# A change to a kernel

A Trainium2 kernel in raw Bass for eight cores. Each change is traced through the code before it is run; then its result is given, and at the end why.

## The inputs

From the reference program:

~~~python
D_MODEL = 1024
BATCH = 1
SEQ = 16384
DEPTH = 1
DEC_BATCH = 8
DEC_SEQ = 32
PAST_LEN = 4096
CHUNK = 64
MIX_WIDTH = D_MODEL
CONV_WIDTH = MIX_WIDTH // 2
CONV_HEADS = 8
CONV_K = 3
CONV_HIST = CONV_K - 1
POOL_WIDTH = MIX_WIDTH - CONV_WIDTH
POOL_WINDOWS = (2, 4, 8, 16)
POOL_GROUPS = len(POOL_WINDOWS)
POOL_GROUP = POOL_WIDTH // POOL_GROUPS
POOL_HIST = max(POOL_WINDOWS) - 1
IN_COLS = 3 * CONV_WIDTH + POOL_WIDTH
D_FF = 4 * D_MODEL
PLE_DIM = 256
EPS = 1e-6
kernel_name = "hybrid_conv_pool_streaming_encoder_step"
def setup_inputs(seed: int = 0) -> dict:
    key = jax.random.key(seed)
    ks = jax.random.split(key, 24)
    f32 = jnp.float32
    nrm = lambda k, s, sc: jax.random.normal(k, s, f32) * sc
    gain = lambda k, s: 1.0 + 0.05 * jax.random.normal(k, s, f32)
    return {
        "x_prompt": nrm(ks[0], (BATCH, SEQ, D_MODEL), 1.0),
        "x_sample": nrm(ks[1], (DEC_BATCH, DEC_SEQ, D_MODEL), 1.0),
        "state_conv": nrm(ks[2], (DEPTH, DEC_BATCH, CONV_HIST, CONV_WIDTH), 1.0),
        "state_pool": nrm(ks[3], (DEPTH, DEC_BATCH, POOL_HIST, POOL_WIDTH), 1.0),
        "p_prompt": nrm(ks[4], (DEPTH, BATCH, SEQ, PLE_DIM), 1.0),
        "p_sample": nrm(ks[5], (DEPTH, DEC_BATCH, DEC_SEQ, PLE_DIM), 1.0),
        "g_mix": gain(ks[6], (DEPTH, D_MODEL)),
        "w_in": nrm(ks[7], (DEPTH, D_MODEL, IN_COLS), D_MODEL ** -0.5),
        "w_conv": nrm(ks[8], (DEPTH, CONV_K, CONV_WIDTH), CONV_K ** -0.5),
        "w_pool": nrm(ks[9], (DEPTH, POOL_GROUPS, POOL_GROUP, POOL_GROUP), POOL_GROUP ** -0.5),
        "pool_scale": gain(ks[10], (DEPTH, POOL_WIDTH)),
        "w_out": nrm(ks[11], (DEPTH, MIX_WIDTH, D_MODEL), MIX_WIDTH ** -0.5),
        "g_mlp": gain(ks[12], (DEPTH, D_MODEL)),
        "w_up": nrm(ks[13], (DEPTH, D_MODEL, D_FF), D_MODEL ** -0.5),
        "w_down": nrm(ks[14], (DEPTH, D_FF, D_MODEL), D_FF ** -0.5),
        "g_ple": gain(ks[15], (DEPTH, D_MODEL)),
        "w_ple": nrm(ks[16], (DEPTH, PLE_DIM, D_MODEL), PLE_DIM ** -0.5),
        "w_ple_gate": nrm(ks[17], (DEPTH, D_MODEL, D_MODEL), D_MODEL ** -0.5),
        "g_final": gain(ks[18], (D_MODEL,)),
    }
~~~

## The kernel

This version passes the check below. Parts that the changes do not touch are left out, as marked.

~~~python
import numpy as np
import concourse.bass as bass
import concourse.mybir as mybir
from concourse.bass_utils import run_bass_kernel_spmd
F32 = mybir.dt.float32
BF16 = mybir.dt.bfloat16
AF = mybir.ActivationFunctionType
ALU = mybir.AluOpType
NCORES = 8
D = 1024
KD = 8
NPT = 2048
NSAMP = 32
NTOK = NPT + NSAMP
NHALO = 16
NT = 5
TN = NTOK // NT
TW0 = TN + NHALO
LASTP = TN - NSAMP
DFF = 4096
NB = 8
FB = DFF // NB
EPS = 1e-6
WINDOWS = (2, 4, 8, 16)
ARENA_BYTES = 212736
ZORDER = [("u", 0), ("u", 1), ("u", 2), ("u", 3), ("v", 0), ("v", 1), ("c", 0), ("c", 1), ("b", 0), ("b", 1),
          ("v", 2), ("v", 3), ("c", 2), ("c", 3), ("b", 2), ("b", 3)]
ZBASE = {"b": 0, "c": 512, "v": 1024, "u": 1536}
CHUNK_COLS = tuple(ZBASE[kind] + 128 * c for kind, c in ZORDER[::2])
CHUNK_OF = {zc: (i // 2, i % 2) for i, zc in enumerate(ZORDER)}
NCST = 16 + 64 + 68 + 32
# ... lines 32 to 34 left out
class Prog:
    ENGS = ("pe", "act", "dve", "pool", "sp")
    def __init__(self, nc):
        self.nc = nc
        self.nodes = []
        self.wr = {}
        self.rd = {}
        self.where = {}
        self.near = {}
        self._cms = []
        self.esem = {e: self._new_sem("s_" + e) for e in ("pe", "act", "dve", "pool")}
    def _new_sem(self, name):
        cm = self.nc.semaphore(name)
        h = cm.__enter__()
        self._cms.append(cm)
        return h
    def close(self):
        for cm in reversed(self._cms):
            cm.__exit__(None, None, None)
    def place(self, key, off, nbytes):
        lo, hi = off, off + nbytes
        mine = []
        for k, (a, b) in self.where.items():
            if a < hi and lo < b:
                mine.append(k)
                self.near[k].append(key)
        assert key not in self.where, key
        self.where[key] = (lo, hi)
        self.near[key] = mine
    def _note(self, engs, fns, cost, reads, writes):
        n = Node()
        n.i, n.engs, n.fns, n.cost = len(self.nodes), engs, fns, cost
        n.preds, n.succs, n.dma, n.flight, n.sem, n.table, n.store = set(), [], False, 0.0, None, None, False
# ... lines 68 to 82 left out
        return n
    def op(self, engs, fns, cost, reads=(), writes=(), table=None):
        if not isinstance(engs, tuple):
            engs = (engs,)
        if not isinstance(fns, (list, tuple)):
            fns = [fns]
        n = self._note(engs, list(fns), cost if isinstance(cost, tuple) else (cost,) * len(engs), reads, writes)
        n.table = table
        return n
    def dma(self, queue, fn, kb, reads=(), writes=(), store=False, after=()):
        n = self._note((queue,), [fn], (0.7,), reads, writes)
        n.preds.update(after)
        n.dma, n.flight, n.store = True, kb / 330.0, store
        n.sem = self._new_sem("d%d" % n.i)
        return n
    def schedule(self):
        nodes = self.nodes
        for n in nodes:
            n.preds = sorted(n.preds, key=lambda m: m.i)
            for m in n.preds:
                m.succs.append(n)
        at, t = {}, 10.0
        for n in nodes:
            if n.engs == ("pe",):
                t += n.cost[0]
                at[n.i] = t
        self.landing = {}
        for _ in range(5):
            self._pass(at, t)
            at = {n.i: self.est[n.i][1] for n in nodes if n.engs == ("pe",)}
            t = max(at.values())
            self._wires()
    def _wires(self):
# ... lines 116 to 120 left out
        while queue:
# ... lines 122 to 125 left out
            for q in active:
                left[q] -= dt / len(active)
                if left[q] < 1e-6:
# ... lines 129 to 132 left out
                    else:
                        del queue[q]
    def _pass(self, at, t):
        nodes = self.nodes
        for n in reversed(nodes):
# ... lines 138 to 149 left out
        place = {q: 0 for q in fixed}
# ... lines 151 to 157 left out
        wire, table = 0.0, None
# ... lines 159 to 208 left out
    def emit(self, block):
# ... lines 210 to 217 left out
        def run(e):
            def body(h):
                seen = {}
                for n in self.order[e]:
# ... lines 222 to 233 left out
                    for f in n.fns:
                        last = f(h)
                    last.then_inc(n.sem, 16 if n.dma else 1)
                if e == "sp":
                    for n in self.nodes:
# ... lines 239 to 246 left out
class Bump:
    def __init__(self, base, limit):
        self.p = base
        self.limit = limit
    def take(self, nbytes):
        nbytes = (nbytes + 63) // 64 * 64
        o = self.p
        self.p += nbytes
        assert self.p <= self.limit, ("SBUF arena overflow", self.p, self.limit)
        return o
def c_act(n):
    return 0.12 + 0.00094 * n
def c_dve(n):
    return 0.15 + 0.00105 * n
def c_acts(n):
    return 0.20 + 0.00097 * n
def c_dves(n):
    return 0.20 + 0.0014 * n
def c_dve2(n):
    return 0.15 + 0.0014 * n
def c_pool(n):
    return 0.12 + 0.0022 * n
def c_pools(n):
    return 0.10 + 0.00105 * n
def c_pe(n):
    return 0.0025 + n / 2400.0
def build_program(debug=False):
    nc = bass.Bass("TRN2", target_bir_lowering=False)
    def din(name, shape):
        return nc.dram_tensor(name, list(shape), F32, kind="ExternalInput").ap()
    def dout(name, shape):
        return nc.dram_tensor(name, list(shape), F32, kind="ExternalOutput").ap()
# ... lines 279 to 284 left out
    w_pool = din("w_pool", (128, 512))
    yt = dout("yt", (NT, 128, KD * TN))
    st_p = dout("st_p", (128, 68)); st_s = dout("st_s", (128, 68))
    arena_cm = nc.sbuf_tensor("arena", [128, ARENA_BYTES // 4], F32)
    arena = arena_cm.__enter__()
    ps_cms = [nc.psum_tensor("ps%d" % i, [128, 512], F32) for i in range(8)]
    PS = [cm.__enter__() for cm in ps_cms]
    pg = Prog(nc)
    def vf32(off, n):
        return arena[:, off // 4: off // 4 + n]
    def vbf(off, n):
        return arena[:, off // 4: off // 4 + n // 2].bitcast(BF16)
    ACCB = 6
    bankrot, kept = [0], {ACCB, ACCB + 1}
    def nextbank():
        while bankrot[0] % 8 in kept:
            bankrot[0] += 1
        b = bankrot[0] % 8
        bankrot[0] += 1
        return b
    per = Bump(0, ARENA_BYTES)
    W = [TW0] + [TN] * (NT - 1)
    X = []
    for t in range(NT):
        o = per.take(KD * W[t] * 4)
        X.append(vf32(o, KD * W[t]).rearrange("p (k n) -> p k n", k=KD))
        for k in range(KD):
            pg.place(("x", t, k), o + k * W[t] * 4, W[t] * 4)
    HBUF, H_o = [], []
    for i in range(3):
        H_o.append(per.take(KD * TW0 * 2))
    o = per.take(NCST * 4); cst = vf32(o, NCST); pg.place(("cst",), o, NCST * 4)
    ccol = cst[:, 0:16]
    invc = cst[:, 16:80].rearrange("p (g n) -> p g n", g=4)
    sthist = cst[:, 80:148].rearrange("p (c n) -> p c n", c=4)
    gcol = cst[:, 148:180].rearrange("p (g k) -> p g k", g=4)
    o = per.take(512); ones = vf32(o, 128); pg.place(("ones",), o, 512)
    o = per.take(64); epsb = vf32(o, 16); pg.place(("epsb",), o, 64)
    o = per.take(KD * TW0 * 4); SQA = vf32(o, KD * TW0)
    SQ = SQA.rearrange("p (k n) -> p k n", k=KD)
    for q in range(4):
        pg.place(("sq", 0, q), o + q * 2 * TW0 * 4, 2 * TW0 * 4)
    for k in range(KD):
        pg.place(("sqk", k), o + k * TW0 * 4, TW0 * 4)
    RT = []
    for i in range(4):
        o = per.take(TW0 * 4); RT.append(vf32(o, TW0)); pg.place(("rt", i), o, TW0 * 4)
    RM = []
    for t in range(NT):
        o = per.take(TN * 4); RM.append(vf32(o, TN)); pg.place(("rm", t), o, TN * 4)
    wout_o = per.take(16384)
    wout = vbf(wout_o, 8192).rearrange("p (h k n) -> p h k n", h=2, k=KD)
    for h in range(2):
        pg.place(("wout", h), wout_o + h * 8192, 8192)
    win_o = per.take(32768)
    win = vbf(win_o, 16384).rearrange("p (h k n) -> p h k n", h=8, k=KD)
    for h in range(8):
        pg.place(("win", h), win_o + h * 4096, 4096)
    R0 = per.p
    r = Bump(R0, ARENA_BYTES)
    MIX = []
    mix_o = r.p
    for w in range(2):
        o = r.take(KD * TN * 2)
        MIX.append(vbf(o, KD * TN).rearrange("p (k n) -> p k n", k=KD))
        for k in range(KD):
            pg.place(("mix", w, k), o + k * TN * 2, TN * 2)
    o = r.take(1024); wpl = vbf(o, 512).rearrange("p (g n) -> p g n", g=4); pg.place(("wpl",), o, 1024)
    class Ctx:
        pass
    def make_ctx(tag, n):
# ... lines 356 to 359 left out
        def piece(name, k, size, dt=4):
            o = c.off[name] = r.take(k * size * dt)
            for i in range(k):
                pg.place((name, tag, i), o + i * size * dt, size * dt)
            v = vf32(o, k * size) if dt == 4 else vbf(o, k * size)
            return v.rearrange("p (k n) -> p k n", k=k)
        c.U = piece("U", 4, n + 15)
# ... lines 367 to 369 left out
        c.S = piece("S", 2, n + 15)
        c.dT = piece("dT", 4, n, 2)
        c.so = vf32(so_o, 68).rearrange("p (c n) -> p c n", c=4); pg.place(("so", tag), so_o, 272)
        return c
    so_o = r.take(68 * 4)
    CP = make_ctx("p", TN)
    CS = make_ctx("s", NSAMP)
    up_o = [win_o, win_o + 16384]
    UPB = [vbf(q, 4096).rearrange("p (k n) -> p k n", k=KD) for q in up_o]
    DNB = [vbf(q + 8192, 4096).rearrange("p (k n) -> p k n", k=4) for q in up_o]
# ... lines 380 to 382 left out
    wgate = vbf(wout_o, 8192).rearrange("p (k n) -> p k n", k=KD); pg.place(("wgate",), wout_o, 16384)
    FT, TMP = [], []
    NFT, NTMP = 4, 6
# ... lines 386 to 401 left out
    PT = []
    for s in range(2):
        o = q.take(2 * TN * 2); PT.append(vbf(o, 2 * TN).rearrange("p (k n) -> p k n", k=2)); pg.place(("pT", s), o, 2 * TN * 2)
    HA = (0, 1, 0, 1, 0)
    HB = (2, 1, 0, 3, 4)
    def xs(t, k, full=False):
        return X[t][:, k, :] if full or t else X[0][:, k, NHALO:TW0]
    def hs(t, k):
        return HBUF[HB[t]][:, k, 0:TN]
    rtrot = [0]
    class Norm:
        def __init__(self, t, stage):
            self.t, self.g, self.full = t, stage, stage == 0
            self.n = W[t] if self.full else TN
        def xg(self):
            t, g, n = self.t, self.g, self.n
            i = (HA if self.full else HB)[t]
            for k in range(KD):
                pg.op("act", lambda e, k=k: e.activation(out=HBUF[i][:, k, 0:n], in_=xs(t, k, self.full), func=AF.Copy,
                                                         scale=gcol[:, g, k:k + 1]),
                      c_acts(n), reads=[("x", t, k), ("cst",)], writes=[("H", i, k)])
        def slot(self):
            if self.g == 1:
                return RM[self.t], ("rm", self.t)
            i = rtrot[0] % 4
            rtrot[0] += 1
            return RT[i][:, 0:self.n], ("rt", i)
        def first(self):
            n = self.n
            self.rt, self.rk = self.slot()
            for q in range(4):
                key, k = ("sq", 0, q), 2 * q
                def square(e, k=k):
                    if e is nc.vector:
                        return e.tensor_tensor(out=SQ[:, k:k + 2, 0:n], in0=X[0][:, k:k + 2, :], in1=X[0][:, k:k + 2, :], op=ALU.mult)
                    return e.activation(out=SQ[:, k:k + 2, 0:n], in_=X[0][:, k:k + 2, :], func=AF.Square)
                pg.op(("act", "dve"), square, (c_act(2 * n), c_dves(2 * n)), reads=[("x", 0, k), ("x", 0, k + 1)], writes=[key])
                pg.op("dve", lambda e, k=k: e.tensor_tensor(out=SQ[:, k, 0:n], in0=SQ[:, k, 0:n], in1=SQ[:, k + 1, 0:n], op=ALU.add),
                      c_dves(n), reads=[key], writes=[key])
        def quarter(self, b, q):
            n = self.n
            pg.op("pe", lambda e: e.matmul(PS[b][:, 0:n], lhsT=ones, rhs=SQ[:, 2 * q, 0:n], start=(q == 0), stop=(q == 3)), 4 * c_pe(n),
                  reads=[("ones",), ("sq", 0, q)], writes=[("ps", b)])
        def pre(self):
            t, n = self.t, self.n
            self.rt, self.rk = self.slot()
            self.src, self.sk = self.rt, self.rk
            adders = "pool" if self.full else ("pool", "dve")
            cost = lambda m: c_pool(m) if self.full else (c_pool(m), c_dves(m))
            xv = X[t] if self.full or t else X[0][:, :, NHALO:TW0]
            for h in range(2):
                base, keys = 4 * h * TW0, [("sq", 0, 2 * h), ("sq", 0, 2 * h + 1)]
                pg.op("act", lambda e, h=h, base=base: e.activation(out=SQA[:, base:base + 4 * n].rearrange("p (k n) -> p k n", k=4),
                                                                    in_=xv[:, 4 * h:4 * h + 4, :], func=AF.Square),
                      c_act(4 * n), reads=[("x", t, 4 * h + i) for i in range(4)], writes=keys)
                for m in (2 * n, n):
                    pg.op(adders, lambda e, m=m, base=base: e.tensor_tensor(out=SQA[:, base:base + m], in0=SQA[:, base:base + m],
                                                                            in1=SQA[:, base + m:base + 2 * m], op=ALU.add),
                          cost(m), reads=keys, writes=keys)
            pg.op(adders, lambda e: e.tensor_tensor(out=self.rt, in0=SQA[:, 0:n], in1=SQA[:, 4 * TW0:4 * TW0 + n], op=ALU.add),
                  cost(n), reads=[("sq", 0, q) for q in range(4)], writes=[self.rk])
        def late(self, last=True):
            top = 3 if last else 5
            t, n, b = self.t, self.n, nextbank()
            rt, rk = self.rt, self.rk = self.slot()
            ri = rk[1]
            at = lambda k: SQA[:, k * TW0:k * TW0 + n]
            for k in range(KD):
                def square(e, k=k):
                    if e is nc.scalar:
                        return e.activation(out=at(k), in_=xs(t, k), func=AF.Square)
                    return e.tensor_tensor(out=at(k), in0=xs(t, k), in1=xs(t, k), op=ALU.mult)
                pg.op(("act", "dve", "pool"), square, (c_act(n), c_dves(n), c_pool(n)), reads=[("x", t, k)], writes=[("sqk", k)])
                if 1 <= k <= top:
                    pg.op("dve", lambda e, k=k: e.tensor_tensor(out=at(0), in0=at(0), in1=at(k), op=ALU.add), c_dves(n),
                          reads=[("sqk", 0), ("sqk", k)], writes=[("sqk", 0)])
            ks = (0,) + tuple(range(top + 1, KD))
            for i, k in enumerate(ks):
                pg.op("pe", lambda e, i=i, k=k: e.matmul(PS[b][:, 0:n], lhsT=ones, rhs=at(k), start=(i == 0), stop=(i == len(ks) - 1)), 4 * c_pe(n),
                      reads=[("ones",), ("sqk", k)], writes=[("ps", b)])
            pg.op("act", lambda e: e.activation(out=rt[:, 0:1], in_=epsb[:, 0:1], func=AF.Sqrt), 0.2,
                  reads=[("tmp", i) for i in range(NTMP)], writes=[rk], table="sqrt")
            self.root(b, 1 if last else 2)
            if not last:
                pg.op("act", lambda e: e.activation(out=RT[(ri + 1) % 4][:, 0:1], in_=epsb[:, 0:1], func=AF.Sigmoid), 0.2,
                      reads=[("ps", b)], writes=[("rt", (ri + 1) % 4)], table="sigmoid")
        def root(self, b, parts):
            n, rt, rk = self.n, self.rt, self.rk
            pg.op("act", lambda e: e.activation(out=rt, in_=PS[b][:, 0:n], func=AF.Sqrt, bias=epsb[:, 0:1], scale=1.0 / D),
                  c_acts(n), reads=[("ps", b), ("epsb",)], writes=[rk], table="sqrt")
            q = (n + parts - 1) // parts
            for a in range(0, n, q):
                pg.op("dve", lambda e, a=a: e.reciprocal(out=rt[:, a:min(a + q, n)], in_=rt[:, a:min(a + q, n)]), 0.06 + 0.0065 * q,
                      reads=[rk], writes=[rk])
        def S(self):
            n, b = self.n, nextbank()
            pg.op("pe", lambda e: e.matmul(PS[b][:, 0:n], lhsT=ones, rhs=self.src, start=True, stop=True), 4 * c_pe(n),
                  reads=[("ones",), self.sk], writes=[("ps", b)])
            self.end(b)
        def end(self, b):
            n, rt, rk = self.n, self.rt, self.rk
            self.root(b, 4)
            if self.full:
                r2, r2k = self.r2, self.r2k = self.slot()
                pg.op("act", lambda e: e.activation(out=r2, in_=rt, func=AF.Square), c_act(n), reads=[rk], writes=[r2k])
        def y(self, shared=()):
            t, g, n = self.t, self.g, self.n
            for k in range(KD):
                if k in shared:
                    pg.op("act", lambda e, k=k: e.activation(out=xs(t, k), in_=xs(t, k), func=AF.Copy, scale=gcol[:, g, k:k + 1]),
                          c_acts(n), reads=[("x", t, k), ("cst",)], writes=[("x", t, k)])
                    pg.op("pool", lambda e, k=k: e.tensor_tensor(out=xs(t, k), in0=xs(t, k), in1=self.rt, op=ALU.mult),
                          c_pool(n), reads=[("x", t, k), self.rk], writes=[("x", t, k)])
                else:
                    pg.op("dve", lambda e, k=k: e.scalar_tensor_tensor(out=xs(t, k), in0=xs(t, k), scalar=gcol[:, g, k:k + 1],
                                                                       in1=self.rt, op0=ALU.mult, op1=ALU.mult),
                          c_dve2(n), reads=[("x", t, k), self.rk, ("cst",)], writes=[("x", t, k)])
                if k % 2 == 1:
                    src = X[t][:, k - 1:k + 1, NHALO:TW0] if t == 0 else X[t][:, k - 1:k + 1, :]
                    pg.dma("sp", lambda e, k=k, src=src: e.dma_start(
                        out=yt[t][:, (k - 1) * TN:(k + 1) * TN].rearrange("p (k n) -> p k n", k=2), in_=src), 2 * TN / 2.0,
                        reads=[("x", t, k - 1), ("x", t, k)], store=True)
    def segs(t):
        if t == 0:
            return [(CP, 0, TN, NHALO)]
        if t < NT - 1:
            return [(CP, 0, TN, 0)]
        return [(CP, 0, LASTP, 0), (CS, LASTP, NSAMP, 0)]
    def zmm(t, kind, c, split=False):
        b, (ch, half), zn, hi = nextbank(), CHUNK_OF[(kind, c)], W[t], HA[t]
        fns = [lambda e, k=k: e.matmul(PS[b][:, 0:zn], lhsT=win[:, ch, k, half * 128:half * 128 + 128], rhs=HBUF[hi][:, k, 0:zn],
                                       start=(k == 0), stop=(k == 7)) for k in range(KD)]
        if split:
            for k in range(KD):
                pg.op("pe", fns[k], c_pe(zn), reads=[("win", ch), ("H", hi, k)], writes=[("ps", b)])
        else:
            pg.op("pe", fns, KD * c_pe(zn), reads=[("win", ch)] + [("H", hi, k) for k in range(KD)], writes=[("ps", b)])
        return b
    def zev(t, kind, c, b):
        for seg in segs(t):
            zevac(t, kind, c, b, c % 2, N1[t], *seg)
        if t < NT - 1 and kind in ("u", "c"):
            name, buf, n = ("U", CP.U, 15) if kind == "u" else ("hcv", CP.hcv, 2)
            pg.op("act", lambda e: e.copy(out=buf[:, c, 0:n], in_=buf[:, c, TN:TN + n]), 0.22,
                  reads=[(name, "p", c)], writes=[(name, "p", c)])
    def zevac(t, kind, c, b, slot, N, C, p0, n, hist):
        T = C.tag
        mo = 0 if C is CP else LASTP
        z0 = p0 + hist
        if kind == "u":
# ... lines 552 to 598 left out
    def pmgroup(t, c):
        b = nextbank()
        ss = segs(t)
        pg.op("pe", [lambda e, C=C, n=n, mo=(0 if C is CP else LASTP): e.matmul(PS[b][:, mo:mo + n], lhsT=wpl[:, c, :], rhs=C.dT[:, c, 0:n],
                                                                               start=True, stop=True) for C, _, n, _ in ss],
              c_pe(TN), reads=[("wpl",)] + [("dT", C.tag, c) for C, _, _, _ in ss], writes=[("ps", b)])
        pg.op("act", lambda e: e.activation(out=MIX[t % 2][:, 4 + c, :], in_=PS[b][:, 0:TN], func=AF.Copy, scale=ccol[:, 12 + c:13 + c]),
              c_act(TN), reads=[("ps", b), ("cst",)], writes=[("mix", t % 2, 4 + c)])
    def addback(t, d, b):
        pg.op("dve", lambda e: e.tensor_tensor(out=xs(t, d), in0=xs(t, d), in1=PS[b][:, 0:TN], op=ALU.add), c_dve(TN),
              reads=[("ps", b), ("x", t, d)], writes=[("x", t, d)])
    def ogroup(t, d):
        b = nextbank()
        order = (4, 5, 6, 7, 0, 1, 2, 3)
        pg.op("pe", [lambda e, k=k, ki=ki: e.matmul(PS[b][:, 0:TN], lhsT=wout[:, d // 4, k, (d % 4) * 128:(d % 4) * 128 + 128],
                                                    rhs=MIX[t % 2][:, k, :], start=(ki == 0), stop=(ki == 7))
                     for ki, k in enumerate(order)], KD * c_pe(TN),
              reads=[("mix", t % 2, k) for k in range(KD)] + [("wout", d // 4)], writes=[("ps", b)])
        addback(t, d, b)
    def state_out(C, n, dst):
        T = C.tag
        pg.op("dve", lambda e: e.tensor_copy(out=C.so[:, :, 0:2], in_=C.hcv[:, :, n:n + 2]), 0.1,
              reads=[("hcv", T, c) for c in range(4)], writes=[("so", T)])
        pg.op("dve", lambda e: e.tensor_copy(out=C.so[:, :, 2:17], in_=C.U[:, :, n:n + 15]), 0.15,
              reads=[("U", T, c) for c in range(4)] + [("so", T)], writes=[("so", T)])
        pg.dma("sp", lambda e: e.dma_start(out=dst.rearrange("p (c n) -> p c n", c=4), in_=C.so), 34, reads=[("so", T)], store=True)
    def load_up(j):
        pg.dma("pool", lambda e: e.dma_start(out=UPB[j % 2], in_=w_up[j % NB].rearrange("p (k n) -> p k n", k=KD)), 2048, writes=[("up", j % 2)])
    def load_dn(j):
        pg.dma("pool", lambda e: e.dma_start(out=DNB[j % 2], in_=w_down[j % NB].rearrange("p (k n) -> p k n", k=4)), 2048, writes=[("dn", j % 2)])
    rrot = [0]
    def ugroup(j, t, w, c):
        b, rs, hi = nextbank(), rrot[0] % NTMP, HB[t]
        rrot[0] += 1
        pg.op("pe", [lambda e, k=k: e.matmul(PS[b][:, 0:TN], lhsT=UPB[j % 2][:, k, c * 128:(c + 1) * 128], rhs=hs(t, k),
                                             start=(k == 0), stop=(k == 7)) for k in range(KD)], KD * c_pe(TN),
              reads=[("up", j % 2)] + [("H", hi, k) for k in range(KD)], writes=[("ps", b)])
        pg.op("dve", lambda e: e.scalar_tensor_tensor(out=TMP[rs], in0=PS[b][:, 0:TN], scalar=0.0, in1=RM[t], op0=ALU.max, op1=ALU.mult),
              c_dve(TN), reads=[("ps", b), ("rm", t)], writes=[("tmp", rs)])
        pg.op("act", lambda e: e.activation(out=FT[w % NFT][:, c, :], in_=TMP[rs], func=AF.Square), c_act(TN),
              reads=[("tmp", rs)], writes=[("fT", w % NFT, c)])
    def dgroup(jw, t, d):
        b = nextbank()
        prs = [(j, w, k) for j, w in jw for k in range(4)]
        pg.op("pe", [lambda e, i=i, j=j, w=w, k=k: e.matmul(PS[b][:, 0:TN], lhsT=DNB[j % 2][:, k, d * 128:(d + 1) * 128],
                                                            rhs=FT[w % NFT][:, k, :], start=(i == 0), stop=(i == len(prs) - 1))
                     for i, (j, w, k) in enumerate(prs)], len(prs) * c_pe(TN),
              reads=[("fT", w % NFT, k) for _, w, k in prs] + [("dn", j % 2) for j, _ in jw], writes=[("ps", b)])
        addback(t, d, b)
    def cple(t, d):
        bp = nextbank()
        pg.op("pe", [lambda e, k=k: e.matmul(PS[bp][:, 0:TN], lhsT=wple[:, k, d * 128:(d + 1) * 128], rhs=PT[t % 2][:, k, :],
                                             start=(k == 0), stop=(k == 1)) for k in range(2)], 2 * c_pe(TN),
              reads=[("pT", t % 2), ("wple",)], writes=[("ps", bp)])
        return bp
    def cgate(t, d):
        hi, bg = HB[t], nextbank()
        pg.op("pe", [lambda e, k=k: e.matmul(PS[bg][:, 0:TN], lhsT=wgate[:, k, d * 128:(d + 1) * 128], rhs=hs(t, k),
                                             start=(k == 0), stop=(k == 7)) for k in range(KD)], KD * c_pe(TN),
              reads=[("H", hi, k) for k in range(KD)] + [("wgate",)], writes=[("ps", bg)])
        return bg
    def cmm(t, d):
        return cple(t, d), cgate(t, d)
    def cev(t, d, banks):
        (bp, bg), qs, N = banks, rrot[0] % NTMP, N3[t]
        rrot[0] += 1
        pg.op("dve", lambda e: e.tensor_tensor(out=TMP[qs], in0=PS[bg][:, 0:TN], in1=N.rt, op=ALU.mult), c_dve(TN),
              reads=[("ps", bg), N.rk], writes=[("tmp", qs)])
        pg.op("act", lambda e: e.activation(out=TMP[qs], in_=TMP[qs], func=AF.Sigmoid), c_act(TN),
              reads=[("tmp", qs)], writes=[("tmp", qs)], table="sigmoid")
        pg.op("dve", lambda e: e.tensor_tensor(out=TMP[qs], in0=PS[bp][:, 0:TN], in1=TMP[qs], op=ALU.mult), c_dve(TN),
              reads=[("ps", bp), ("tmp", qs)], writes=[("tmp", qs)])
        pg.op(("pool", "dve"), lambda e: e.tensor_tensor(out=xs(t, d), in0=xs(t, d), in1=TMP[qs], op=ALU.add), (c_pool(TN), c_dves(TN)),
              reads=[("tmp", qs), ("x", t, d)], writes=[("x", t, d)])
    def loadp(t):
        pg.dma("pool", lambda e: e.dma_start(out=PT[t % 2], in_=ppt[t].rearrange("p (k n) -> p k n", k=2)), 416,
               writes=[("pT", t % 2)])
    N1 = [Norm(t, 0) for t in range(NT)]
    N2 = [Norm(t, 1) for t in range(NT)]
    N3 = [Norm(t, 2) for t in range(NT)]
    NL = [Norm(t, 3) for t in range(NT)]
    def loadwin(h, after=()):
        return pg.dma("pool", lambda e: e.dma_start(out=win[:, h, :, :], in_=w_in[h].rearrange("p (k n) -> p k n", k=KD)), 1024,
                      writes=[("win", h)], after=after)
    def loadx(t, after):
        return [pg.dma("sp", lambda e, hf=hf: e.dma_start(out=X[t][:, 4 * hf:4 * hf + 4, :],
                                                          in_=xt[t - 1][:, 4 * hf * TN:(4 * hf + 4) * TN].rearrange("p (k n) -> p k n", k=4)),
                       4 * TN / 2.0, writes=[("x", t, 4 * hf + i) for i in range(4)], after=after) for hf in range(2)]
    pg.dma("sp", lambda e: e.dma_start(out=cst, in_=cstd), 90, writes=[("cst",)])
    wq = [loadwin(0)]
    for q in range(4):
        pg.dma("sp", lambda e, q=q: e.dma_start(out=X[0][:, 2 * q:2 * q + 2, :],
                                                in_=xt0[:, 2 * q * TW0:(2 * q + 2) * TW0].rearrange("p (k n) -> p k n", k=2)),
               1.6 * TW0, writes=[("x", 0, 2 * q), ("x", 0, 2 * q + 1)])
    pg.op("dve", lambda e: e.memset(epsb, EPS), 0.1, writes=[("epsb",)])
    pg.op("dve", lambda e: e.memset(ones, 1.0), 0.1, writes=[("ones",)])
    pg.op("act", lambda e: e.activation(out=RT[3][:, 0:1], in_=epsb[:, 0:1], func=AF.Sqrt), 0.2, reads=[("epsb",)],
          writes=[("rt", 3)], table="sqrt")
    for h in range(1, 8):
        wq.append(loadwin(h))
    pg.dma("pool", lambda e: e.dma_start(out=wpl, in_=w_pool.rearrange("p (g n) -> p g n", g=4)), 128, writes=[("wpl",)])
    wo = [pg.dma("pool", lambda e, h=h: e.dma_start(out=wout[:, h, :, :], in_=w_out[h].rearrange("p (k n) -> p k n", k=KD)), 2048,
                 writes=[("wout", h)]) for h in range(2)]
    x1 = loadx(1, [wq[1]])
    loadx(4, loadx(3, loadx(2, [wo[0]])))
    pg.op("dve", lambda e: e.tensor_copy(out=CS.hcv[:, :, 0:2], in_=sthist[:, :, 0:2]), 0.1, reads=[("cst",)],
          writes=[("hcv", "s", c) for c in range(4)])
    pg.op("dve", lambda e: e.tensor_copy(out=CS.U[:, :, 0:15], in_=sthist[:, :, 2:17]), 0.1, reads=[("cst",)],
          writes=[("U", "s", c) for c in range(4)])
    def zhold(t, lo, hi):
        held = []
        for i in range(lo, hi):
            kind, c = ZORDER[i]
            b = zmm(t, kind, c, split=(t == 0 and i == 0))
            held.append((kind, c, b))
            kept.add(b)
        return held
    def zflush(t, held):
        for kind, c, b in held:
            if t > 0 and kind == "u":
                pmgroup(t - 1, c)
            kept.discard(b)
            zev(t, kind, c, b)
    def zrun(t, lo, hi):
        for i in range(lo, hi):
            zflush(t, zhold(t, i, i + 1))
# ... lines 725 to 745 left out
    sb = nextbank()
# ... lines 747 to 749 left out
    held = zhold(0, 0, 1)
# ... lines 751 to 759 left out
    held = zhold(1, 0, 2)
# ... lines 761 to 768 left out
    L = NT - 1
# ... lines 770 to 775 left out
    def up(j, t):
        w = fw[0]
        fw[0] += 1
        for c in range(4):
            ugroup(j, t, w, c)
        return (j, w)
    def down(jw, t, mid=()):
        mid = dict(mid)
        for d in range(KD):
            dgroup(jw, t, d)
            for st in mid.get(d, ()):
                st()
    def gate(t, d):
        cev(t, d, cmm(t, d))
    N2[2].xg()
    N2[2].pre()
    a0 = up(0, 0)
    for c in range(4):
# ... lines 794 to 796 left out
    for d in range(KD):
        ogroup(L, d)
    down([a0], 0)
    pg.dma("pool", lambda e: e.dma_start(out=wgate, in_=w_gate.rearrange("p (k n) -> p k n", k=KD)), 4096, writes=[("wgate",)])
    pg.dma("pool", lambda e: e.dma_start(out=wple, in_=w_ple.rearrange("p (k n) -> p k n", k=2)), 1024, writes=[("wple",)])
    loadp(0)
    loadp(1)
# ... lines 804 to 806 left out
    N2[4].xg()
    N2[3].pre()
    down([a1], 1)
    N2[3].S()
    prev = (a2, 2)
    runs = [(j, (0, 1, 2)) for j in range(1, NB)] + [(j, (3, 4)) for j in range(3)] + [(j, (3,)) for j in range(3, NB)]
    runs += [(j, (4,)) for j in range(NB - 1, 2, -1)]
    steps = [(r, j, t) for r, (j, ts) in enumerate(runs) for t in ts]
    A = next(i for i, (r, j, t) in enumerate(steps) if t == 3)
    def after(r):
        j = 0 if r < 0 else runs[r][0]
        for k, _ in runs[r + 1:]:
            if k % 2 == j % 2:
                return None if k == j else k
        return None
    mids = {}
    def at(i, d, f):
        mids.setdefault(i, {}).setdefault(d, []).append(f)
    for g in range(3):
        i = A + 4 * g
        at(i, 7, N3[g].S)
        for d in range(KD):
            at(i + 1 + d // 4, 2 * (d % 4) + 1, lambda g=g, d=d: gate(g, d))
        at(i + 3, 7, NL[g].S)
    i = A + 12
    at(i, 4, N3[3].S)
    for d, (k, w) in enumerate(((0, 5), (0, 7), (1, 1), (1, 3), (1, 5), (1, 7), (2, 1), (2, 3))):
        at(i + k, w, lambda d=d: gate(3, d))
    at(i + 2, 3, NL[3].pre)
    at(i + 3, 3, NL[3].S)
    for i, (r, j, t) in enumerate(steps):
        a = up(j, t)
        if (i + 1 == len(steps) or steps[i + 1][0] != r) and after(r) is not None:
            load_up(after(r))
        if i == 1:
            N2[4].pre()
        if i == 3:
            N2[4].S()
        q = i - A
        g, ph = q // 4, q % 4
        if 0 <= q:
            if ph == 0:
                if 0 < g < 4:
                    NL[g - 1].y(range(KD))
                    if g + 1 < NT:
                        loadp(g + 1)
                if g < 3:
                    N3[g].xg()
                    N3[g].pre()
            elif ph == 3 and g < 3:
                NL[g].pre()
        down([prev[0]], prev[1], mids.get(i, {}))
        if i == A + 15:
            NL[3].y(range(KD))
        if i == 0 or steps[i - 1][0] != r:
            if after(r - 1) is not None:
                load_dn(after(r - 1))
        if i == A + 11:
            N3[3].xg()
            N3[3].pre()
        prev = (a, t)
    down([prev[0]], prev[1])
    N3[4].xg()
    held = []
    for d in range(6):
        held.append(cgate(4, d))
        kept.add(held[d])
    N3[4].late(last=False)
    for d in range(KD):
        bp = cple(4, d)
        if d >= 6:
            held.append(cgate(4, d))
        cev(4, d, (bp, held[d]))
        kept.discard(held[d])
    NL[4].late()
    NL[4].y((1, 4, 7))
    pg.schedule()
    if debug:
        return pg
    with nc.Block() as block:
        pg.emit(block)
    pg.close()
    for cm in reversed(ps_cms):
        cm.__exit__(None, None, None)
    arena_cm.__exit__(None, None, None)
    return nc
def _cst(core, w_conv, pool_scale, sconv, spool, gains):
    out = np.empty((128, NCST), np.float32)
    out[:, 0:12] = w_conv.reshape(12, 128).T
    out[:, 12:16] = pool_scale.reshape(4, 128).T
    for g, w in enumerate(WINDOWS):
        cnt = np.minimum(np.arange(16) + 1, w) if core == 0 else np.full(16, w)
        out[:, 16 + 16 * g:32 + 16 * g] = (1.0 / cnt.astype(np.float32))[None, :]
    hist = np.concatenate([sconv, spool], axis=0).reshape(17, 4, 128)
    out[:, 80:148] = hist.transpose(2, 1, 0).reshape(128, 68)
    out[:, 148:180] = np.stack(gains).reshape(32, 128).T
    return out
def _rows(w, k):
    return np.ascontiguousarray(w.reshape(k, 128, -1).transpose(1, 0, 2).reshape(128, -1))
def kernel(x_prompt, x_sample, state_conv, state_pool, p_prompt, p_sample, g_mix, w_in, w_conv,
# ... lines 907 to 921 left out
    for c in range(NCORES):
# ... lines 923 to 925 left out
        m["xt0"] = _rows(np.concatenate([halo, tok[:TN]], axis=0).T, KD)
        m["xt"] = np.stack([_rows(tok[t * TN:(t + 1) * TN].T, KD) for t in range(1, NT)])
        pt = np.concatenate([ppr[c * NPT:(c + 1) * NPT], psmp[c]], axis=0)
        m["ppt"] = np.stack([_rows(pt[t * TN:(t + 1) * TN].T, 2) for t in range(NT)])
# ... lines 930 to 937 left out
    def state(a):
        return np.ascontiguousarray(a.reshape(128, 4, 17).transpose(2, 1, 0).reshape(17, 512))
    last = state(rs[NCORES - 1]["st_p"])
# ... lines 941 to 944 left out
~~~

## The check

Each version is built for the chip and then run in the instruction-level simulator with its race detector on. The run must end, and the outputs must be finite and agree with the reference within bounds. A version can fail by a data race, a semaphore race, a deadlock, NaN or inf, wrong values, a read of memory that it has not written, or a refusal by the build. The simulator fills memory that was never written with NaN and refuses most reads of bytes that still belong to an earlier tile.

## Change 1, to the kernel above

~~~diff
--- before.py
+++ after.py
@@ -460,31 +460,37 @@
                           cost(m), reads=keys, writes=keys)
             pg.op(adders, lambda e: e.tensor_tensor(out=self.rt, in0=SQA[:, 0:n], in1=SQA[:, 4 * TW0:4 * TW0 + n], op=ALU.add),
                   cost(n), reads=[("sq", 0, q) for q in range(4)], writes=[self.rk])
-        def late(self, last=True):
-            top = 3 if last else 5
+        def late(self):
+            top = 5
             t, n, b = self.t, self.n, nextbank()
             rt, rk = self.rt, self.rk = self.slot()
             ri = rk[1]
-            at = lambda k: SQA[:, k * TW0:k * TW0 + n]
             for k in range(KD):
-                def square(e, k=k):
-                    if e is nc.scalar:
-                        return e.activation(out=at(k), in_=xs(t, k), func=AF.Square)
-                    return e.tensor_tensor(out=at(k), in0=xs(t, k), in1=xs(t, k), op=ALU.mult)
-                pg.op(("act", "dve", "pool"), square, (c_act(n), c_dves(n), c_pool(n)), reads=[("x", t, k)], writes=[("sqk", k)])
+                self.square(k, ("act", "dve", "pool"))
                 if 1 <= k <= top:
-                    pg.op("dve", lambda e, k=k: e.tensor_tensor(out=at(0), in0=at(0), in1=at(k), op=ALU.add), c_dves(n),
-                          reads=[("sqk", 0), ("sqk", k)], writes=[("sqk", 0)])
+                    pg.op(("dve", "pool"), lambda e, k=k: e.tensor_tensor(out=self.at(0), in0=self.at(0), in1=self.at(k), op=ALU.add),
+                          (c_dves(n), c_pool(n)), reads=[("sqk", 0), ("sqk", k)], writes=[("sqk", 0)])
             ks = (0,) + tuple(range(top + 1, KD))
             for i, k in enumerate(ks):
-                pg.op("pe", lambda e, i=i, k=k: e.matmul(PS[b][:, 0:n], lhsT=ones, rhs=at(k), start=(i == 0), stop=(i == len(ks) - 1)), 4 * c_pe(n),
-                      reads=[("ones",), ("sqk", k)], writes=[("ps", b)])
+                self.onesum(b, k, i == 0, i == len(ks) - 1)
             pg.op("act", lambda e: e.activation(out=rt[:, 0:1], in_=epsb[:, 0:1], func=AF.Sqrt), 0.2,
                   reads=[("tmp", i) for i in range(NTMP)], writes=[rk], table="sqrt")
-            self.root(b, 1 if last else 2)
-            if not last:
-                pg.op("act", lambda e: e.activation(out=RT[(ri + 1) % 4][:, 0:1], in_=epsb[:, 0:1], func=AF.Sigmoid), 0.2,
-                      reads=[("ps", b)], writes=[("rt", (ri + 1) % 4)], table="sigmoid")
+            self.root(b, 2)
+            pg.op("act", lambda e: e.activation(out=RT[(ri + 1) % 4][:, 0:1], in_=epsb[:, 0:1], func=AF.Sigmoid), 0.2,
+                  reads=[("ps", b)], writes=[("rt", (ri + 1) % 4)], table="sigmoid")
+        def at(self, k):
+            return SQA[:, k * TW0:k * TW0 + self.n]
+        def square(self, k, engs):
+            t, n = self.t, self.n
+            cost = {"act": c_act(n), "dve": c_dves(n), "pool": c_pool(n)}
+            def square(e):
+                if e is nc.scalar:
+                    return e.activation(out=self.at(k), in_=xs(t, k), func=AF.Square)
+                return e.tensor_tensor(out=self.at(k), in0=xs(t, k), in1=xs(t, k), op=ALU.mult)
+            pg.op(engs, square, tuple(cost[e] for e in engs), reads=[("x", t, k)], writes=[("sqk", k)])
+        def onesum(self, b, k, start, stop):
+            pg.op("pe", lambda e: e.matmul(PS[b][:, 0:self.n], lhsT=ones, rhs=self.at(k), start=start, stop=stop), 4 * c_pe(self.n),
+                  reads=[("ones",), ("sqk", k)], writes=[("ps", b)])
         def root(self, b, parts):
             n, rt, rk = self.n, self.rt, self.rk
             pg.op("act", lambda e: e.activation(out=rt, in_=PS[b][:, 0:n], func=AF.Sqrt, bias=epsb[:, 0:1], scale=1.0 / D),
@@ -504,6 +510,34 @@
             if self.full:
                 r2, r2k = self.r2, self.r2k = self.slot()
                 pg.op("act", lambda e: e.activation(out=r2, in_=rt, func=AF.Square), c_act(n), reads=[rk], writes=[r2k])
+        def finish(self, b, pooled):
+            t, g, n = self.t, self.g, self.n
+            rt, rk = self.slot()
+            pg.op("act", lambda e: e.activation(out=rt[:, 0:1], in_=epsb[:, 0:1], func=AF.Sqrt), 0.2,
+                  reads=[("tmp", i) for i in range(NTMP)], writes=[rk], table="sqrt")
+            for k in pooled:
+                pg.op("act", lambda e, k=k: e.activation(out=xs(t, k), in_=xs(t, k), func=AF.Copy, scale=gcol[:, g, k:k + 1]),
+                      c_acts(n), reads=[("x", t, k), ("sqk", k), ("cst",)], writes=[("x", t, k)])
+            h = n // 2
+            pg.op("act", lambda e: e.activation(out=PS[b][:, 0:n], in_=PS[b][:, 0:n], func=AF.Sqrt, bias=epsb[:, 0:1], scale=1.0 / D),
+                  c_acts(n), reads=[("ps", b), ("epsb",)], writes=[("ps", b)], table="sqrt")
+            for a in (0, h):
+                pg.op("dve", lambda e, a=a: e.reciprocal(out=PS[b][:, a:a + h], in_=PS[b][:, a:a + h]), 0.06 + 0.0065 * h,
+                      reads=[("ps", b)], writes=[("ps", b)])
+            pg.op("act", lambda e: e.copy(out=rt, in_=PS[b][:, 0:n]), c_act(n), reads=[("ps", b)], writes=[rk])
+            for k in range(KD):
+                if k in pooled:
+                    pg.op("pool", lambda e, k=k: e.tensor_tensor(out=xs(t, k), in0=xs(t, k), in1=rt, op=ALU.mult),
+                          c_pool(n), reads=[("x", t, k), rk], writes=[("x", t, k)])
+                else:
+                    pg.op("dve", lambda e, k=k: e.scalar_tensor_tensor(out=xs(t, k), in0=xs(t, k), scalar=gcol[:, g, k:k + 1],
+                                                                       in1=PS[b][:, 0:n], op0=ALU.mult, op1=ALU.mult),
+                          c_dve(n), reads=[("x", t, k), ("ps", b), ("cst",)], writes=[("x", t, k)])
+            for ks in ((0, 1), (2, 3), (4, 5), (6,), (7,)):
+                lo, hi = ks[0], ks[-1] + 1
+                pg.dma("sp", lambda e, lo=lo, hi=hi: e.dma_start(
+                    out=yt[t][:, lo * TN:hi * TN].rearrange("p (k n) -> p k n", k=hi - lo), in_=X[t][:, lo:hi, :]), (hi - lo) * TN / 2.0,
+                    reads=[("x", t, k) for k in ks], store=True)
         def y(self, shared=()):
             t, g, n = self.t, self.g, self.n
             for k in range(KD):
@@ -651,25 +685,27 @@
                                              start=(k == 0), stop=(k == 1)) for k in range(2)], 2 * c_pe(TN),
               reads=[("pT", t % 2), ("wple",)], writes=[("ps", bp)])
         return bp
-    def cgate(t, d):
-        hi, bg = HB[t], nextbank()
+    def cgate(t, d, ks=range(KD), bg=None):
+        hi, bg = HB[t], nextbank() if bg is None else bg
         pg.op("pe", [lambda e, k=k: e.matmul(PS[bg][:, 0:TN], lhsT=wgate[:, k, d * 128:(d + 1) * 128], rhs=hs(t, k),
-                                             start=(k == 0), stop=(k == 7)) for k in range(KD)], KD * c_pe(TN),
-              reads=[("H", hi, k) for k in range(KD)] + [("wgate",)], writes=[("ps", bg)])
+                                             start=(k == 0), stop=(k == 7)) for k in ks], len(ks) * c_pe(TN),
+              reads=[("H", hi, k) for k in ks] + [("wgate",)], writes=[("ps", bg)])
         return bg
     def cmm(t, d):
         return cple(t, d), cgate(t, d)
-    def cev(t, d, banks):
+    def cev(t, d, banks, inps=False):
         (bp, bg), qs, N = banks, rrot[0] % NTMP, N3[t]
         rrot[0] += 1
         pg.op("dve", lambda e: e.tensor_tensor(out=TMP[qs], in0=PS[bg][:, 0:TN], in1=N.rt, op=ALU.mult), c_dve(TN),
               reads=[("ps", bg), N.rk], writes=[("tmp", qs)])
         pg.op("act", lambda e: e.activation(out=TMP[qs], in_=TMP[qs], func=AF.Sigmoid), c_act(TN),
               reads=[("tmp", qs)], writes=[("tmp", qs)], table="sigmoid")
-        pg.op("dve", lambda e: e.tensor_tensor(out=TMP[qs], in0=PS[bp][:, 0:TN], in1=TMP[qs], op=ALU.mult), c_dve(TN),
-              reads=[("ps", bp), ("tmp", qs)], writes=[("tmp", qs)])
-        pg.op(("pool", "dve"), lambda e: e.tensor_tensor(out=xs(t, d), in0=xs(t, d), in1=TMP[qs], op=ALU.add), (c_pool(TN), c_dves(TN)),
-              reads=[("tmp", qs), ("x", t, d)], writes=[("x", t, d)])
+        out, key = (PS[bp][:, 0:TN], ("ps", bp)) if inps else (TMP[qs], ("tmp", qs))
+        pg.op("dve", lambda e: e.tensor_tensor(out=out, in0=PS[bp][:, 0:TN], in1=TMP[qs], op=ALU.mult), c_dve(TN),
+              reads=[("ps", bp), ("tmp", qs)], writes=[key])
+        pg.op("dve" if inps else "pool" if t == NT - 1 else ("pool", "dve"),
+              lambda e: e.tensor_tensor(out=xs(t, d), in0=xs(t, d), in1=out, op=ALU.add),
+              c_dve(TN) if inps else c_pool(TN) if t == NT - 1 else (c_pool(TN), c_dves(TN)), reads=[key, ("x", t, d)], writes=[("x", t, d)])
     def loadp(t):
         pg.dma("pool", lambda e: e.dma_start(out=PT[t % 2], in_=ppt[t].rearrange("p (k n) -> p k n", k=2)), 416,
                writes=[("pT", t % 2)])
@@ -830,10 +866,10 @@
         at(i + 3, 7, NL[g].S)
     i = A + 12
     at(i, 4, N3[3].S)
-    for d, (k, w) in enumerate(((0, 5), (0, 7), (1, 1), (1, 3), (1, 5), (1, 7), (2, 1), (2, 3))):
+    for d, (k, w) in enumerate(((0, 5), (0, 6), (0, 7), (1, 1), (1, 2), (1, 4), (1, 5), (1, 7))):
         at(i + k, w, lambda d=d: gate(3, d))
-    at(i + 2, 3, NL[3].pre)
-    at(i + 3, 3, NL[3].S)
+    at(i + 2, 0, NL[3].pre)
+    at(i + 2, 7, NL[3].S)
     for i, (r, j, t) in enumerate(steps):
         a = up(j, t)
         if (i + 1 == len(steps) or steps[i + 1][0] != r) and after(r) is not None:
@@ -855,9 +891,9 @@
                     N3[g].pre()
             elif ph == 3 and g < 3:
                 NL[g].pre()
-        down([prev[0]], prev[1], mids.get(i, {}))
         if i == A + 15:
             NL[3].y(range(KD))
+        down([prev[0]], prev[1], mids.get(i, {}))
         if i == 0 or steps[i - 1][0] != r:
             if after(r - 1) is not None:
                 load_dn(after(r - 1))
@@ -868,18 +904,32 @@
     down([prev[0]], prev[1])
     N3[4].xg()
     held = []
-    for d in range(6):
+    def hold4(d):
         held.append(cgate(4, d))
         kept.add(held[d])
-    N3[4].late(last=False)
+    for d in range(2):
+        held.append(cgate(4, d, range(6)))
+        kept.add(held[d])
+    for d in range(2):
+        cgate(4, d, range(6, KD), held[d])
+    N3[4].late()
+    for d in range(2, 6):
+        hold4(d)
+    N, sb = NL[4], None
     for d in range(KD):
-        bp = cple(4, d)
-        if d >= 6:
-            held.append(cgate(4, d))
-        cev(4, d, (bp, held[d]))
+        cev(4, d, (cple(4, d), held[d]), inps=d >= 6)
         kept.discard(held[d])
-    NL[4].late()
-    NL[4].y((1, 4, 7))
+        if d < 2:
+            hold4(6 + d)
+        N.square(d, ("act", "pool") if d < 4 else ("act",))
+        if d == 4:
+            sb = nextbank()
+            kept.add(sb)
+        if d >= 4:
+            N.onesum(sb, d - 4, d == 4, False)
+    for k in range(4, KD):
+        N.onesum(sb, k, False, k == 7)
+    N.finish(sb, (1, 3, 5))
     pg.schedule()
     if debug:
         return pg
~~~

### Trace

1. Hunks in order.
- `late`: `top = 5` fixed; adds into `at(0)` may go to "pool"; `at`, `square`, `onesum` become methods. Keys ("sqk", k), ("ps", b), ("rt", i).
- New `finish`: Sqrt and reciprocal in place in `PS[b]`, ACT copy to `rt`, scaling of `X[4]`, five stores to `yt[4]`.
- `cgate` takes `ks` and `bg`; `cev` takes `inps` (product written into `PS[bp]`); tile 4's add fixed to "pool" otherwise.
- `gate(3, d)` hooks, `NL[3].pre` and `NL[3].S` move earlier.
- `NL[3].y` moves before `down` at `i == A + 15`.
- Tail: split gate groups, `late` between holds, `sb` accumulated by `onesum`, `finish(sb, (1, 3, 5))`.

The lines of `_note` that turn keys into edges and the waits in `body` are left out; ordering below is read from the declared keys.

2. Which banks are in `kept` at the tail? The initial set is `{ACCB, ACCB + 1}` = {6, 7}. With those still held, the passing tail's six `kept.add(held[d])` would fill all eight and the `nextbank()` in `late` would loop for ever. So 6 and 7 are free by then. Call the rotation pointer at the tail r0, banks r0 to r7.

3. Rotation by hand.
- `cgate` d=0, 1 take r0, r1, both kept. The second calls pass `bg=held[d]`; `nextbank() if bg is None else bg` takes no bank.
- `late` takes r2, not kept.
- `hold4(2..5)` takes r3, r4, r5, r6. Free: r2, r7. `held[d]` indexes correctly, since the list has length d before each append.
- d=0: `cple` r7; discard r0; `hold4(6)` takes r0.
- d=1: skip r0, r1; `cple` r2; discard r1; `hold4(7)` skips r3 to r6 and takes r7. Free: r1, r2.
- d=2: `cple` r1; discard r3. d=3: r2; discard r4. d=4: r3; discard r5; `sb` = r4, kept.
- d=5: r5; discard r6. d=6: r6, gate r0. d=7: skip r7, take r0 (discarded at d=6), gate r7.

No call finds all eight kept, and no `cple` lands on a held bank or on `sb`. Each reuse (r7 after `cev(4,0)`, r2 after `root`, r4 after `cev(4,3)`) follows readers that declare ("ps", bank).

4. Can a split group lose its partial sum? Bank r0 gets k=0..5 with `start=(k == 0)`, r1 likewise, then k=6, 7 on each with `stop=(k == 7)`. The Trainium skill, "PSUM — Partial Sum Buffer", states that a first matmul clears written-bits only in its own bank, that two groups open at once in one bank and quadrant cannot both start with a first matmul, and that matmuls complete in program order. Here the groups sit in different banks. `sb` starts at d=4 (`onesum(sb, 0, True, False)`), takes k=1, 2, 3 at d=5, 6, 7, then k=4..7 with stop at 7: eight terms, each once. The `cple` starts in between hit r5, r6, r0, never r4. All declare writes to ("ps", r4), so the start stays first.

5. Who writes `at(k)` before `onesum` reads it? `N.square(d, ...)` follows `cev(4, d)` and reads ("x", 4, d) after the add, writing ("sqk", d), 416 columns at offset d·432. `onesum` reads the same slice. The earlier user, `N3[4].late`, read ("sqk", 0), ("sqk", 6), ("sqk", 7) on PE and 1..5 in the adds, all declared before. `("act",)` is a tuple with a one-element cost, which `op` accepts. On pool, `square` and the `late` adds touch SBUF only.

6. `cev` with `inps`: the multiply reads `PS[bp]` and SBUF `TMP[qs]`, writes fp32 to `PS[bp]`; the add reads `xs` and `PS[bp]`. Each has one PSUM tensor input, a 4-byte write, and the engine is "dve", so pool never sees PSUM. The conditional parses as dve / pool / tuple, and the cost expression matches. The next start on r0 or r6 does not occur, so engine-written data meets no accumulation.

7. RT slots. Say `N3[4].late` takes slot s; the dummy Sigmoid writes column 0 of s+1. `finish` calls `self.slot()` with g=3 and gets s+1, whole 416 columns written by the copy. `N3[4].rt` in s survives all eight `cev`. For tile 3: `N3[3].pre` takes a slot at A+11; the gates end at (A+13, 7); `NL[3].pre` takes the next slot at (A+14, 0), `S` at (A+14, 7), `y` at A+15. No other `slot()` falls between, as `g < 3` excludes those steps. At (A+12, 4) `N3[3].S` precedes the first gate at (A+12, 5). Tile 3's last `down` is at A+11 (steps A..A+10 hold tile 3's eight blocks), so `X[3]` is complete. The `down` at A+15 works on tile 4, so moving `y` past it alters no data.

8. `finish` arithmetic. `h` = 208, two halves cover 416. Sqrt of sum/1024 + eps, then reciprocal, in place. Pooled k = 1, 3, 5 get the gain on ACT after their square (reads ("sqk", k), ("x", 4, k)), then `rt` on pool; the others get gain and `PS[b]` in one DVE instruction whose scalar is in SBUF. Stores cover 0..7 once, and `X[4]` is 416 wide, matching `yt[4]`. Values agree with the old `y`.

9. Is bank r4 touched by two engines at once? After the second reciprocal, ACT runs `e.copy(out=rt, in_=PS[b][:, 0:n])` with `reads=[("ps", b)], writes=[rk]`. DVE runs five `scalar_tensor_tensor` (k = 0, 2, 4, 6, 7) with `in1=PS[b][:, 0:n]` and `reads=[("x", t, k), ("ps", b), ("cst",)], writes=[("x", t, k)]`. Both become ready on the same reciprocal, on all 128 partitions. They share only ("ps", b), and both as a read; no write key joins them. The same skill page states that two engines on one bank and quadrant collide, a ScalarE read against a VectorE read included. The printed keys give no order here.

10. Does any line close it? `rk` is read only by the pool multiplies, not by the DVE ones. In the printed passing code every bank has readers of one engine only: `root`, `pmgroup` and the dummy Sigmoid on ACT, `addback`, `ugroup` and `cev` on DVE. So this is the first printed bank with readers on two engines. Whether `_note` chains readers of a "ps" key, or `zevac` already mixes them, lies in the lines left out.

11. Weighing. Banks, groups, slots and values close in steps 3 to 8. One place stays open: the ACT copy and the DVE reads of r4 in `finish`. The printed lines leave them unordered on every schedule, and both follow the same reciprocal, so they would overlap. An edge could come only from unseen lines of `_note`, which keeps a real chance of a pass. The forecast is a PSUM bank conflict at the end of the run.

Verdict before the run: it fails with a data race (chance of passing: 46 in 100).

### Result

The version failed with a data race.

~~~text
PsumBankConflict: PSUM bank conflict (core 0): DVE READ(ps0) and the earlier Activation READ(ps0) both use PSUM bank 0, partitions 0-31, and nothing orders them: the earlier instruction is Activation instruction #507 and engine DVE is only synchronized with Activation instructions through #506.
Prior Instruction I-1756 : ACT TensorCopy out=[dt.float32@arena_set+27040:[[53184, 128], [1, 416]]] in=[dt.float32@ps0_set:[[512, 128], [1, 416]]]  update:S[s_act]++1
Current Instruction I-3882 : DVE TensorScalarPtr out=[dt.float32@arena_set+13440:[[53184, 128], [1, 416]]] in=[dt.float32@arena_set+13440:[[53184, 128], [1, 416]], dt.float32@arena_set+22124:[[53184, 128], [1, 1]], dt.float32@ps0_set:[[512, 128], [1, 416]]] op0=AluOpType.mult reverse0=False op1=AluOpType.mult reverse1=False apply_transpose=False is_tensor_scalar_addr=False is_scalar_tensor_tensor=True is_tensor_tensor_scan=False negate_second_output=False  update:S[s_dve]++1
~~~

## Trying a fix

Steps 9 and 10 found it. ACT #507 is the `e.copy` of `finish`: bank 0 (`sb`, r4) into arena word 27040, which is `RT[3]`. The DVE instruction multiplies `X[4]` k=0 at 13440 by the gain at 22124; DVE has seen ACT only through #506. The copy must own ("ps", b).

~~~diff
--- before.py
+++ after.py
@@ -525,5 +525,5 @@
                 pg.op("dve", lambda e, a=a: e.reciprocal(out=PS[b][:, a:a + h], in_=PS[b][:, a:a + h]), 0.06 + 0.0065 * h,
                       reads=[("ps", b)], writes=[("ps", b)])
-            pg.op("act", lambda e: e.copy(out=rt, in_=PS[b][:, 0:n]), c_act(n), reads=[("ps", b)], writes=[rk])
+            pg.op("act", lambda e: e.copy(out=rt, in_=PS[b][:, 0:n]), c_act(n), reads=[("ps", b)], writes=[rk, ("ps", b)])
             for k in range(KD):
                 if k in pooled:
~~~

With ("ps", b) among the copy's writes, the five DVE multiplies read a key last written on ACT, so each follows the copy, which itself follows both reciprocals. No bank, slot or byte changes, and the new edge points forward in program order, so it closes no cycle. No other printed bank has readers on two engines. What remains is a fault in the new tail that the conflict hid, or one through a left-out line; neither looks likely. Chance of passing: 88 in 100.

The patched version passed the check.

The run confirms the repair and meets the check's bounds; the patched version was not run on a chip. It cures the fault: the declared write orders two reads that really collide. It gives up their overlap and fixes the copy as the first. "The copy must own" overstates it: a copy on DVE, or multiplies that also read `rk`, would order them too. That a declared write makes such an edge rests on the left-out lines of `_note`; the printed lines do not show it, and the passing run bears it out.

## Why change 1 failed

Two engines may not access one PSUM bank and quadrant at once, a ScalarE read against a VectorE read included. The rule comes from the Trainium skill, "PSUM — Partial Sum Buffer". Before the change, `root` had ACT take the sum out of the bank into `rt`, and `y` read `self.rt` in SBUF, so DVE never read the sum in that bank.

A chip would be harmed when the two reads overlap: that page reports status 1004 and mostly wrong data for colliding readers (not run here).

The trace in hindsight. Step 9 decided it. Step 3 has one false detail: "d=1: skip r0, r1". The pointer stands at r1 after `hold4(6)` takes r0, so only r1 is skipped; `cple` still takes r2 and the later banks hold. Step 2 concludes too much: the passing tail shows only that banks 6 and 7 were not both still held; that both were free, on which step 3 builds, rests on left-out lines. Step 10 left open whether `_note` chains readers of a "ps" key; the message settles that no wait was emitted between these two. The failing run stopped at this conflict and said nothing of the values in step 8; the patched version ran to the end, and its outputs agree with the reference within the bounds.

To carry over. When a change leaves a result in a PSUM bank for later instructions, list the engine of every access, reads and writes alike. Where two engines access the same bank and quadrant, check that a written key or a wait orders them, since a shared read declaration gave no order here.
